# Reordered start-up loads: the input activations arrive in four column pieces, the first weight tile is loaded ahead of them, and its high/low split is done earlier

A Trainium2 kernel in raw Bass, reviewed for correctness before it was run.

## The reference

~~~python
import jax, jax.numpy as jnp
from jax import lax
import numpy as np
D_MODEL = 1024
BATCH = 1
SEQ = 512
DEPTH = 2
DEC_BATCH = 8
DEC_SEQ = 8
PAST_LEN = 1024
PAGE_SIZE = 128
HEAD_DIM = 64
MIX_WIDTH = D_MODEL
H_A = (MIX_WIDTH // 2) // HEAD_DIM
D_A = H_A * HEAD_DIM
D_B = MIX_WIDTH - D_A
G_B = 8
DG_B = D_B // G_B
H_C = (MIX_WIDTH // 2) // HEAD_DIM
D_C = H_C * HEAD_DIM
D_D = MIX_WIDTH - D_C
CHUNK = 128
QBLOCK = 128
CONV_W = 3
D_FF = 4 * D_MODEL
N_EVEN = (DEPTH + 1) // 2
N_ODD = DEPTH // 2
EPS = 1e-6
FORGET_BIAS = 2.0
EVEN_WIDTHS = (D_A, D_A, D_A, H_A, D_B, D_B)
ODD_WIDTHS = (D_C, D_C, D_C, D_D, D_D, D_D)
kernel_name = "fox_sgu_stickbreak_shortconv_decoder_step"
def _split(p, widths):
    parts, start = [], 0
    for w in widths:
        parts.append(p[..., start:start + w])
        start += w
    return parts
def rms_norm(x, g):
    xf = x.astype(jnp.float32)
    y = xf * lax.rsqrt(jnp.mean(xf * xf, axis=-1, keepdims=True) + EPS) * g.astype(jnp.float32)
    return y.astype(x.dtype)
def layer_norm(x, g, b):
    xf = x.astype(jnp.float32)
    mu = jnp.mean(xf, axis=-1, keepdims=True)
    xc = xf - mu
    var = jnp.mean(xc * xc, axis=-1, keepdims=True)
    y = xc * lax.rsqrt(var + EPS) * g.astype(jnp.float32) + b.astype(jnp.float32)
    return y.astype(x.dtype)
def gather_pages(cache, page_table):
    g = cache[page_table]
    return g.reshape((g.shape[0], g.shape[1] * g.shape[2]) + g.shape[3:])
def sweep_query_blocks(fn, q_args, qpos):
    t = qpos.shape[0]
    nb = t // QBLOCK
    blocks = tuple(jnp.moveaxis(a.reshape((a.shape[0], nb, QBLOCK) + a.shape[2:]), 1, 0) for a in q_args)
    out = lax.map(lambda args: fn(*args[0], args[1]), (blocks, qpos.reshape(nb, QBLOCK)))
    out = jnp.moveaxis(out, 0, 1)
    return out.reshape((out.shape[0], t) + out.shape[3:])
def fox_attend(q, fq, qpos, k, fk, v, kpos):
    s = jnp.einsum("bqhd,bkhd->bhqk", q, k, preferred_element_type=jnp.float32) * (HEAD_DIM ** -0.5)
    s = s + jnp.swapaxes(fq, 1, 2)[..., :, None] - jnp.swapaxes(fk, 1, 2)[..., None, :]
    s = jnp.where(kpos[None, :] <= qpos[:, None], s, -jnp.inf)
    p = jax.nn.softmax(s, axis=-1)
    return jnp.einsum("bhqk,bkhd->bqhd", p.astype(v.dtype), v)
def sb_attend(q, qpos, k, v, kpos):
    z = jnp.einsum("bqhd,bkhd->bhqk", q, k, preferred_element_type=jnp.float32) * (HEAD_DIM ** -0.5)
    mask = kpos[None, :] < qpos[:, None]
    log_keep = jnp.where(mask, jax.nn.log_sigmoid(-z), 0.0)
    later = lax.cumsum(log_keep, axis=3, reverse=True) - log_keep
    a = jnp.where(mask, jnp.exp(jax.nn.log_sigmoid(z) + later), 0.0)
    return jnp.einsum("bhqk,bkhd->bqhd", a.astype(v.dtype), v)
def sgu_spatial(vn, w_s, b_s):
    b, t, _ = vn.shape
    nc = -(-t // CHUNK)
    vp = jnp.pad(vn, ((0, 0), (0, nc * CHUNK - t), (0, 0))).reshape(b, nc, CHUNK, G_B, DG_B)
    mixed = jnp.einsum("gts,bcsgd->bctgd", jnp.tril(w_s), vp) + b_s.T[None, None, :, :, None]
    return mixed.reshape(b, nc * CHUNK, D_B)[:, :t]
def even_mixer(h, w_in, b_forget, sgu_g, sgu_b, w_s, b_s, w_out, past):
    b, t, _ = h.shape
    q, k, v, f_logit, u_g, v_g = _split(h @ w_in, EVEN_WIDTHS)
    q = q.reshape(b, t, H_A, HEAD_DIM)
    k = k.reshape(b, t, H_A, HEAD_DIM)
    v = v.reshape(b, t, H_A, HEAD_DIM)
    logf = jax.nn.log_sigmoid(f_logit.astype(jnp.float32) + b_forget.astype(jnp.float32))
    if past is None:
        kpos = jnp.arange(t)
        qpos = kpos
        k_all, v_all, logf_all = k, v, logf
    else:
        pk, pv, plogf = past
        n_past = pk.shape[1]
        qpos = n_past + jnp.arange(t)
        kpos = jnp.arange(n_past + t)
        k_all = jnp.concatenate([pk.astype(k.dtype), k], axis=1)
        v_all = jnp.concatenate([pv.astype(v.dtype), v], axis=1)
        logf_all = jnp.concatenate([plogf.astype(jnp.float32), logf], axis=1)
    F = jnp.cumsum(logf_all, axis=1)
    Fq = F[:, -t:]
    if past is None:
        a = sweep_query_blocks(lambda qb, fb, pb: fox_attend(qb, fb, pb, k_all, F, v_all, kpos), (q, Fq), qpos)
    else:
        a = fox_attend(q, Fq, qpos, k_all, F, v_all, kpos)
    vn = layer_norm(v_g, sgu_g, sgu_b)
    out_b = u_g * sgu_spatial(vn, w_s, b_s)
    y = jnp.concatenate([a.reshape(b, t, D_A), out_b], axis=-1) @ w_out
    return y, (k, v, logf, vn)
def odd_mixer(h, w_in, conv_w, w_out, past):
    b, t, _ = h.shape
    q, k, v, gate_b, gate_c, h_in = _split(h @ w_in, ODD_WIDTHS)
    q = q.reshape(b, t, H_C, HEAD_DIM)
    k = k.reshape(b, t, H_C, HEAD_DIM)
    v = v.reshape(b, t, H_C, HEAD_DIM)
    u = gate_c * h_in
    if past is None:
        prev = jnp.zeros((b, CONV_W - 1, D_D), u.dtype)
        kpos = jnp.arange(t)
        qpos = kpos
        k_all, v_all = k, v
    else:
        pk, pv, prev = past
        n_past = pk.shape[1]
        qpos = n_past + jnp.arange(t)
        kpos = jnp.arange(n_past + t)
        k_all = jnp.concatenate([pk.astype(k.dtype), k], axis=1)
        v_all = jnp.concatenate([pv.astype(v.dtype), v], axis=1)
    u_ext = jnp.concatenate([prev.astype(u.dtype), u], axis=1)
    conv = conv_w[0] * u_ext[:, 0:t]
    for j in range(1, CONV_W):
        conv = conv + conv_w[j] * u_ext[:, j:j + t]
    out_d = gate_b * conv
    new_conv = u_ext[:, -(CONV_W - 1):]
    if past is None:
        a = sweep_query_blocks(lambda qb, pb: sb_attend(qb, pb, k_all, v_all, kpos), (q,), qpos)
    else:
        a = sb_attend(q, qpos, k_all, v_all, kpos)
    y = jnp.concatenate([a.reshape(b, t, D_C), out_d], axis=-1) @ w_out
    return y, (k, v, new_conv)
def trunk(x, g_mix, g_mlp, g_final, w_up, w_down, w_in_even, b_forget, sgu_g, sgu_b, w_spatial, b_spatial,
          w_out_even, w_in_odd, conv_w, w_out_odd, cache):
    even_rows, odd_rows = [], []
    for layer in range(DEPTH):
        i = layer // 2
        h = rms_norm(x, g_mix[layer])
        if layer % 2 == 0:
            past = None
            if cache is not None:
                pt = cache[0]
                past = (gather_pages(cache[1][i], pt), gather_pages(cache[2][i], pt), gather_pages(cache[3][i], pt))
            mix, rows = even_mixer(h, w_in_even[i], b_forget[i], sgu_g[i], sgu_b[i], w_spatial[i], b_spatial[i],
                                   w_out_even[i], past)
            even_rows.append(rows)
        else:
            past = None
            if cache is not None:
                pt = cache[0]
                past = (gather_pages(cache[4][i], pt), gather_pages(cache[5][i], pt), cache[6][i])
            mix, rows = odd_mixer(h, w_in_odd[i], conv_w[i], w_out_odd[i], past)
            odd_rows.append(rows)
        x = x + mix
        h = rms_norm(x, g_mlp[layer])
        x = x + jnp.square(jax.nn.relu(h @ w_up[layer])) @ w_down[layer]
    y = rms_norm(x, g_final)
    even_new = [jnp.stack(r, axis=0) for r in zip(*even_rows)]
    odd_new = [jnp.stack(r, axis=0) for r in zip(*odd_rows)]
    return y, even_new, odd_new
def setup_inputs(seed: int = 0) -> dict:
    key = jax.random.key(seed)
    ks = jax.random.split(key, 26)
    f32 = jnp.float32
    n_pages = PAST_LEN // PAGE_SIZE
    n_used = DEC_BATCH * n_pages
    n_pool = n_used + max(1, n_used // 4)
    def nrm(k, shape, scale):
        return jax.random.normal(k, shape, f32) * scale
    x_prompt = nrm(ks[0], (BATCH, SEQ, D_MODEL), 1.0)
    x_sample = nrm(ks[1], (DEC_BATCH, DEC_SEQ, D_MODEL), 1.0)
    cache_fox_k = nrm(ks[2], (N_EVEN, n_pool, PAGE_SIZE, H_A, HEAD_DIM), 1.0)
    cache_fox_v = nrm(ks[3], (N_EVEN, n_pool, PAGE_SIZE, H_A, HEAD_DIM), 1.0)
    cache_fox_logf = jax.nn.log_sigmoid(FORGET_BIAS + nrm(ks[4], (N_EVEN, n_pool, PAGE_SIZE, H_A), 1.0))
    cache_sb_k = nrm(ks[5], (N_ODD, n_pool, PAGE_SIZE, H_C, HEAD_DIM), 1.0)
    cache_sb_v = nrm(ks[6], (N_ODD, n_pool, PAGE_SIZE, H_C, HEAD_DIM), 1.0)
    state_conv = nrm(ks[7], (N_ODD, DEC_BATCH, CONV_W - 1, D_D), 1.0)
    page_table = jax.random.permutation(ks[8], n_pool)[:n_used].reshape(DEC_BATCH, n_pages).astype(jnp.int32)
    g_mix = 1.0 + nrm(ks[9], (DEPTH, D_MODEL), 0.02)
    g_mlp = 1.0 + nrm(ks[10], (DEPTH, D_MODEL), 0.02)
    g_final = 1.0 + nrm(ks[11], (D_MODEL,), 0.02)
    w_up = nrm(ks[12], (DEPTH, D_MODEL, D_FF), D_MODEL ** -0.5)
    w_down = nrm(ks[13], (DEPTH, D_FF, D_MODEL), D_FF ** -0.5)
    w_in_even = nrm(ks[14], (N_EVEN, D_MODEL, sum(EVEN_WIDTHS)), D_MODEL ** -0.5)
    b_forget = FORGET_BIAS + nrm(ks[15], (N_EVEN, H_A), 0.1)
    sgu_g = 1.0 + nrm(ks[16], (N_EVEN, D_B), 0.02)
    sgu_b = nrm(ks[17], (N_EVEN, D_B), 0.02)
    w_spatial = nrm(ks[18], (N_EVEN, G_B, CHUNK, CHUNK), CHUNK ** -0.5)
    b_spatial = 1.0 + nrm(ks[19], (N_EVEN, G_B, CHUNK), 0.02)
    w_out_even = nrm(ks[20], (N_EVEN, MIX_WIDTH, D_MODEL), MIX_WIDTH ** -0.5)
    w_in_odd = nrm(ks[21], (N_ODD, D_MODEL, sum(ODD_WIDTHS)), D_MODEL ** -0.5)
    conv_w = nrm(ks[22], (N_ODD, CONV_W, D_D), CONV_W ** -0.5)
    w_out_odd = nrm(ks[23], (N_ODD, MIX_WIDTH, D_MODEL), MIX_WIDTH ** -0.5)
    return {
        "x_prompt": x_prompt, "x_sample": x_sample,
        "cache_fox_k": cache_fox_k, "cache_fox_v": cache_fox_v, "cache_fox_logf": cache_fox_logf,
        "cache_sb_k": cache_sb_k, "cache_sb_v": cache_sb_v, "state_conv": state_conv,
        "page_table": page_table,
        "g_mix": g_mix, "g_mlp": g_mlp, "g_final": g_final, "w_up": w_up, "w_down": w_down,
        "w_in_even": w_in_even, "b_forget": b_forget, "sgu_g": sgu_g, "sgu_b": sgu_b,
        "w_spatial": w_spatial, "b_spatial": b_spatial, "w_out_even": w_out_even,
        "w_in_odd": w_in_odd, "conv_w": conv_w, "w_out_odd": w_out_odd,
    }
def reference(x_prompt, x_sample, cache_fox_k, cache_fox_v, cache_fox_logf, cache_sb_k, cache_sb_v, state_conv,
              page_table, g_mix, g_mlp, g_final, w_up, w_down, w_in_even, b_forget, sgu_g, sgu_b, w_spatial,
              b_spatial, w_out_even, w_in_odd, conv_w, w_out_odd):
    y_prompt, p_even, p_odd = trunk(x_prompt, g_mix, g_mlp, g_final, w_up, w_down, w_in_even, b_forget, sgu_g,
                                    sgu_b, w_spatial, b_spatial, w_out_even, w_in_odd, conv_w, w_out_odd, None)
    cache = (page_table, cache_fox_k, cache_fox_v, cache_fox_logf, cache_sb_k, cache_sb_v, state_conv)
    y_sample, s_even, s_odd = trunk(x_sample, g_mix, g_mlp, g_final, w_up, w_down, w_in_even, b_forget, sgu_g,
                                    sgu_b, w_spatial, b_spatial, w_out_even, w_in_odd, conv_w, w_out_odd, cache)
    p_fox_k, p_fox_v, p_fox_logf, _ = p_even
    p_sb_k, p_sb_v, p_conv = p_odd
    s_fox_k, s_fox_v, s_fox_logf, s_sgu_v = s_even
    s_sb_k, s_sb_v, s_conv = s_odd
    return (y_prompt, y_sample, p_fox_k, p_fox_v, p_fox_logf, p_sb_k, p_sb_v, p_conv,
            s_fox_k, s_fox_v, s_fox_logf, s_sb_k, s_sb_v, s_conv, s_sgu_v)
_drawn_inputs = setup_inputs
def setup_inputs(seed=0):
    import zlib
    import numpy as np
    out = dict(_drawn_inputs(seed))
    spreads = {}
    factors = {'g_final': 22.334,
     'sgu_g': 7.794,
     'sgu_b': 8.298,
     'b_spatial': 3.165,
     'cache_fox_logf': 2.995,
     'g_mlp': 3.9,
     'cache_sb_k': 8.0,
     'cache_sb_v': 4.917,
     'state_conv': 4.119}
    for name, (base, spread) in spreads.items():
        noise = np.random.default_rng([zlib.crc32(name.encode()), seed]).standard_normal(out[name].shape)
        drawn = base * np.exp(spread * noise) if base else spread * noise
        out[name] = __import__('jax').numpy.asarray(drawn.astype(out[name].dtype))
    for name, factor in factors.items():
        out[name] = (out[name] * factor).astype(out[name].dtype)
    return out
~~~

## The kernel before

This version passed the check below.

Parts that the change does not touch are left out, as marked.

~~~python
import concourse.bass as bass
from concourse import mybir
from contextlib import ExitStack
def trunk(nc, x_prompt, x_sample, cache_fox_k, cache_fox_v, cache_fox_logf, cache_sb_k, cache_sb_v, state_conv,
          page_table, g_mix, g_mlp, g_final, w_up, w_down, w_in_even, b_forget, sgu_g, sgu_b, w_spatial,
          b_spatial, w_out_even, w_in_odd, conv_w, w_out_odd,
          y_prompt, y_sample, p_fox_k, p_fox_v, p_fox_logf, p_sb_k, p_sb_v, p_conv,
          s_fox_k, s_fox_v, s_fox_logf, s_sb_k, s_sb_v, s_conv, s_sgu_v):
    F32, F32R, I32 = mybir.dt.float32, mybir.dt.float32r, mybir.dt.int32
    ALU, ACT, AX = mybir.AluOpType, mybir.ActivationFunctionType, mybir.AxisListType
    ds = bass.ds
    P = 128
    NP = x_prompt.shape[1]
    NB, NT = x_sample.shape[0], x_sample.shape[1]
    NS = NB * NT
    T = NP + NS
    TH = T // 2
    DM = x_prompt.shape[2]
    KT = DM // P
    TT = NP // P
    NH, HD = cache_fox_k.shape[3], cache_fox_k.shape[4]
    DA = NH * HD
    CT = DA // P
    POOL = cache_fox_k.shape[1]
    PG = page_table.shape[1]
    FG = w_up.shape[2] // DM
    GB = w_spatial.shape[1]
    QS = float(HD) ** -0.5
    EPS = 1e-6
    NEG = -1e30
    HT = NH * NT
    NCV = conv_w.shape[1]
# ... lines 33 to 37 left out
    G_END = G_MLP1 + 2 * FG * KT
    ctx = ExitStack()
    with ctx:
# ... lines 41 to 49 left out
        X = place("X", [P, KT, T], F32)
        h_addr = at[0]
        HH = place("HH", [P, KT, T], F32R)
        HL = place("HL", [P, KT, T], F32R)
        Y = place("Y", [P, KT, T], F32, h_addr)
        WR = [place(f"WR{i}", [P, KT, P], F32) for i in range(2)]
        WH = [place(f"WH{i}", [P, KT, P], F32R) for i in range(2)]
        WL = [place(f"WL{i}", [P, KT, P], F32R) for i in range(2)]
        r_addr = at[0]
        R = place("R", [P, T], F32)
        SQS = place("SQS", [P, T], F32)
        TMP = place("TMP", [P, 2, T], F32)
# ... lines 62 to 76 left out
        vec = place("vec", [P, n_vec], F32)
        pages = place("pages", [1, NB * PG], I32)
        bf = place("bf", [P, NH], F32)
        lf_addr = at[0]
        LF = place("LF", [P, 4, TT + 1, NH], F32)
# ... lines 82 to 94 left out
        YN = place("YN", [P, TT + 1, DM], F32, h2_addr)
        XN = place("XN", [P, TT + 1, DM], F32, arena)
        at[0] = arena
        PA = place("PA", [P, 3 * CT, T], F32)
        vn_addr = at[0]
        VN = place("VN", [P, TT + 1, DA], F32)
        kr_addr = at[0]
        KR = place("KR", [P, 4, DA], F32)
# ... lines 103 to 106 left out
        VR = place("VR", [P, PG, DA], F32)
# ... lines 108 to 111 left out
        WSN = place("WSN", [P, GB, P], F32, vr_addr)
        WST = place("WST", [P, GB, P], F32, vr_addr + 4096)
        g_row = place("g_row", [P, DA], F32, vr_addr + 8192)
        b_row = place("b_row", [P, DA], F32, vr_addr + 10240)
        bs_row = place("bs_row", [P, CT, P], F32, vr_addr + 12288)
        WBD = place("WBD", [NS, GB, NB, NT], F32, vr_addr + 14336)
        scratch = at[0]
        NPAIR = NB // 2
        KTB = place("KTB", [P, 2, CT, 4 * P], F32)
        pt_addr = at[0]
        PT = place("PT", [P, 2, 13, P], F32)
        Pd = place("Pd", [P, PG * P], F32)
        RD = place("RD", [P, P], F32)
        PTN = place("PTN", [NS, CT, 2, 2 * NT], F32)
        side_addr = at[0]
        DR = place("DR", [P, PG * P], F32R)
        FR = place("FR", [P, NP], F32R)
        RES = place("RES", [P, CT, T], F32)
        UE = place("UE", [P, 2 + NP], F32, side_addr)
        SE = place("SE", [P, CT, NB, 2 + NT], F32, side_addr + 2080)
        tail = place("tail", [P, CT, 2 + 2 * NB], F32, side_addr + 3360)
        tail_n = place("tail_n", [2 + 2 * NB, DA], F32, side_addr + 3648)
        prev_n = tail_n
        PB = place("PB", [P, CT, T], F32, scratch)
        GN = place("GN", [P, TT + 1, DA], F32, scratch + CT * T * 4)
        wf_addr = scratch + CT * T * 4 + (TT + 1) * DA * 4
        WF = place("WF", [P, KT, P], F32, wf_addr)
        WFH = place("WFH", [P, KT, P], F32R, wf_addr + KT * P * 4)
        WFL = place("WFL", [P, KT, P], F32R, wf_addr + 2 * KT * P * 4)
        FT = place("FT", [NH, T], F32, wf_addr + 3 * KT * P * 4)
        kn_addr = side_addr - (TT + 1) * DA * 4
        KN = place("KN", [P, TT + 1, DA], F32, kn_addr)
        DD = place("DD", [P, PG, 2, NB * NH], F32, kn_addr - 4096)
        v_addr = arena + 2 * CT * T * 4
        set_addr = scratch + 1024
        WR.append(place("WR3", [P, KT, P], F32, set_addr))
        WH.append(place("WH3", [P, KT, P], F32R, set_addr + KT * P * 4))
        WL.append(place("WL3", [P, KT, P], F32R, set_addr + 2 * KT * P * 4))
        PTS = place("PTS", [P, PG, CT, 3, 2 * NT], F32, v_addr)
        MSK = place("MSK", [NS, NPAIR, P], F32, v_addr)
        FP = place("FP", [P, TT, P], F32, v_addr + 2048)
        QB = place("QB", [P, CT, NPAIR, 3, 2 * NT], F32, v_addr + 6144)
        PICK = place("PICK", [P, NPAIR, P], F32R, past_addr)
        PP = place("PP", [P, 2, 2, NP], F32, r_addr)
        SN = place("SN", [P, NPAIR, NS], F32, r_addr + 8192)
        BP = [ctx.enter_context(nc.psum_tensor(f"BP{i}", [P, 1024], F32)) for i in range(2)]
        BD = ctx.enter_context(nc.psum_tensor("BD", [P, 1024], F32))
        BK = ctx.enter_context(nc.psum_tensor("BK", [P, 512], F32))
        BU = ctx.enter_context(nc.psum_tensor("BU", [P, 512], F32))
        B = [BP[0][:, 0:512], BP[0][:, 512:1024], BP[1][:, 0:512], BP[1][:, 512:1024],
             BD[:, 0:512], BD[:, 512:1024], BK[:, :], BU[:, :]]
        B4, B5, B6, B7 = B[4:]
        S = {}
        def sems(*names):
            for n in names:
                S[n] = ctx.enter_context(nc.semaphore(n))
        sems("w_loaded0", "w_loaded1", "w_loaded2", "w_high", "w_low", "unit_done", "evac_dve",
             "vec_in", "x_in0", "x_in1", "vec_set", "small_in", "lfp_in", "sgu_in", "state_in", "pt_in", "wf_in",
             "consts", "ident_set", "zeroed", "vec_turned", "x_turned", "x_copied", "squared",
             "sum_step", "rms_sum", "rms_mean", "rms_ln", "rms_scale", "norm_high", "norm_low",
             "lf_turned", "lf_copied", "lf_suffix_step", "lf_suffixed", "lf_tail", "d_past",
             "wf_high", "wf_low", "f_logits", "f_copied", "f_turned", "f_biased", "f_abs", "f_exp", "f_ln", "f_logf", "F_sums", "F_set",
             "up_relu", "relu_squared", "ff_high",
             "ws_turned", "ws_masked", "rep_done", "bd_set", "ln_step", "ln_var", "ln_scale", "ln_done", "mixed", "sgu_step", "side_scaled",
             "half_done", "half_out", "side_high", "side_low", "state_turned", "se_set", "conv_step",
             "tail_set", "tail_turned", "tail_copied",
             "y_turned", "y_copied", "y_scaled", "stored", "stored_y", "stored_kn")
        for L in range(2):
            sems(f"nat_turned{L}", f"nat_dve{L}", f"nat_act{L}",
                 *[f"k_in{L}_{i}" for i in range(4)], *[f"v_in{L}_{i}" for i in range(2)])
        sems("k_turned", "kt_act", "kt_dve", "qb_zeroed", "queries_set", "pts_zeroed", "new_scores", "new_top",
             "fox_set", "fox_turned", "fox_high", "fox_low", "twin_set",
             "scores", "row_top", "row_exp", "row_scale", "weights", "w_turned", "pt_act", "pt_second",
             "sb_part", "sb_ln", "sb_step", "sb_shift",
             "av", "av_out", "o_high", "o_low", "page_scores", "sample_top_part", "sample_top", "sample_weights", "sample_sum", "sample_scale",
             "dsb_part", "dsb_ln", "dsb_step", "dsb_shift",
             "new_softplus", "new_step", "new_weights",
             "ws_blocks", "pts_act", "pts_dve", "ptn_set", "v_used", "rd_set", "rd_turned", "os_set", "os_high", "os_low", "sqs_zeroed",
             "stored_v")
        NORM_G = [0, 2 * KT, KT, 3 * KT, 4 * KT]
        CONV_V = 5 * KT
        def unit_loop(eng, body, g0, n, lead=None, i0=0):
            first = 2 if lead else 0
            for u in range(first):
                body(g0 + u, i0 + u, u, "next", None if u else lead)
            with eng.Fori(0, (n - first) // 2) as it:
# ... lines 198 to 203 left out
        FCOL = 3 * DA
        cache_k = [cache_fox_k, cache_sb_k]
        cache_v = [cache_fox_v, cache_sb_v]
        MLP_ORDER = [("up", 0), ("up", 1), ("down", 0), ("up", 2), ("down", 1), ("up", 3), ("down", 2), ("down", 3)]
        G_IN, G_OUT, G_MLP = [G_IN0, G_IN1], [G_OUT0, G_OUT1], [G_MLP0, G_MLP1]
# ... lines 209 to 211 left out
        G_QKV = [G_IN[L] + n_first[L] for L in range(2)]
        G_SIDE = [G_QKV[L] + 3 * CT for L in range(2)]
        NG = TT + 1
        NAT = [[("g", i) for i in range(TT + 1)] + [("k", i) for i in range(TT + 1)] + [("v", i) for i in range(TT + 1)],
# ... lines 216 to 231 left out
        N_STORES = 3 + 2
        NGRP = NB * PG // 4
        NTASK = CT * TT
        SLOTS = NTASK + 4
# ... lines 236 to 261 left out
                return [(k, 0), (k, 1)]
            return [(6 + (k - 6) // 2, k % 2)] if k < 18 else []
        def first_slot(L, j):
            return j if j < 6 else 2 * j - 6
        def half_count(L, j, h):
            return 2 * j + h
        def side_col(L, j):
            return FCOL + (NH + j * P if L == 0 else (CT * (1, 2, 0)[j % 3] + j // 3) * P)
        SIDE_OUT = [{1: (0, 1), 2: (2, 3)}, {18: (0, 1, 2, 3)}]
        ATT_OUT = [{11: (0,), 13: (1,), 17: (2,), 19: (3,)}, {19: (0, 1, 2, 3)}]
        def width(m):
            return (m % TT + 1) * P
        def pair_bank(m):
            return BP[m % 2][:, :].rearrange("p (e n) -> p e n", e=2)[:, :, 0:width(m)]
        def pair_rows(m):
            return PP[:, m % 2, :, 0:width(m)]
        def pt_blocks(m, e):
            i = m % TT
            return PT[:, e, i:i + 3 * i + 1:3, :]
        def turned_blocks(m, e):
            return BP[m % 2][:, e * NP:e * NP + width(m)].rearrange("p (j q) -> p j q", q=P)
        ST_TOP, ST_SUM, ST_REC = 0, 4, 8
        ST_PART, ST_NTOP, ST_DTOP, ST_DSUM, ST_NSUM, ST_DREC, ST_TOTAL = 12, 16, 20, 24, 28, 32, 36
        def stat(col, n=1):
            return small[:, col:col + n]
        block = ctx.enter_context(nc.Block())
        @block.sync
        def _(sp):
            def load_x(h):
                cols = slice(h * DA, (h + 1) * DA)
                sp.dma_start(XN[:, 0:TT, cols], x_prompt[0][:, cols].rearrange("(i p) d -> p i d", p=P)).then_inc(S[f"x_in{h}"], 16)
                sp.dma_start(XN[0:NS, TT, cols], x_sample.rearrange("b t d -> (b t) d")[:, cols]).then_inc(S[f"x_in{h}"], 16)
            def load_first(g):
                c0 = FCOL + NH + CT * P + g * P
                sp.dma_start(WR[g][:, :, :], in_v[0][:, :, c0:c0 + P]).then_inc(S[f"w_loaded{g}"], 16)
            load_x(0)
            sp.dma_start(pages[0:1, :], page_table.rearrange("(o a) b -> o (a b)", o=1)).then_inc(S["pt_in"], 16)
            sp.dma_start(vec_rows[0:2 * KT, :], g_mix.rearrange("l (k p) -> (l k) p", p=P)).then_inc(S["vec_in"], 16)
            sp.dma_start(vec_rows[2 * KT:4 * KT, :], g_mlp.rearrange("l (k p) -> (l k) p", p=P)).then_inc(S["vec_in"], 16)
            sp.dma_start(vec_rows[4 * KT:5 * KT, :], g_final.rearrange("(k p) -> k p", p=P)).then_inc(S["vec_in"], 16)
            sp.dma_start(vec_rows[5 * KT:n_vec, :], conv_w[0].rearrange("w (k p) -> (w k) p", p=P)).then_inc(S["vec_in"], 16)
            load_first(0)
            load_first(1)
            load_x(1)
            load_first(2)
            sp.dma_start(bf[:, :], b_forget[0:1, :].partition_broadcast(P)).then_inc(S["small_in"], 16)
            sp.dma_start(WSN[:, :, :], w_spatial[0].rearrange("g t s -> t g s")).then_inc(S["sgu_in"], 16)
            sp.dma_start(g_row[:, :], sgu_g[0:1, :].partition_broadcast(P)).then_inc(S["sgu_in"], 16)
            sp.dma_start(b_row[:, :], sgu_b[0:1, :].partition_broadcast(P)).then_inc(S["sgu_in"], 16)
            for g8 in range(GB):
                sp.dma_start(bs_row[HD * (g8 % 2):HD * (g8 % 2) + HD, g8 // 2, :],
                             b_spatial[0, g8:g8 + 1, :].partition_broadcast(HD)).then_inc(S["sgu_in"], 16)
            def load_weights(view, col0):
                def body(g, i, u, more=None):
                    sp.wait_ge(S["w_low"], g + 1)
                    sp.dma_start(WR[u][:, :, :], view[:, :, ds(i * P + col0, P)]).then_inc(S[f"w_loaded{u}"], 16)
                return body
            for L in range(2):
                if L == 0:
                    load_weights(in_v[0], FCOL + NH + CT * P + 3 * P)(3, 0, 1, None)
                    sp.dma_start(WF[:, :, :], in_v[0][:, :, FCOL:FCOL + P]).then_inc(S["wf_in"], 16)
                else:
                    for u in range(2):
                        load_weights(in_v[1], 0)(G_IN[1] + u, u, u, None)
                def load_side(j):
                    g = G_SIDE[L] + j
                    sp.wait_ge(S["w_low"], g + 1)
                    sp.dma_start(WR[g % 2][:, :, :], in_v[L][:, :, side_col(L, j):side_col(L, j) + P]).then_inc(S[f"w_loaded{g % 2}"], 16)
                def load_k(n):
                    v = sp.value_load(pages[0:1, k_page(L, n):k_page(L, n) + 1], min_val=0, max_val=POOL - 1)
                    t = NB * PG * L + n
                    if t >= 4:
# ... lines 334 to 336 left out
                def load_v(p, g):
# ... lines 338 to 342 left out
                    for jj in range(4):
                        q = v_page(L, p, g, jj)
                        v = sp.value_load(pages[0:1, q:q + 1], min_val=0, max_val=POOL - 1)
                        sp.dma_start(v_tile(g, jj), cache_v[L][0][ds(v, 1)].rearrange("o p h d -> (o p) (h d)")
                                     ).then_inc(S[f"v_in{L}_{g % 2}"], 16)
# ... lines 348 to 400 left out
        def _(pool):
# ... lines 402 to 420 left out
            sel(out=seq_same[:], in_=seq_same[:], compare_op=ALU.is_ge, fill=0.0, base=NT - 1, pattern=[[NT, NB]], channel_multiplier=-1)
            for t, cmp, rows, base, fill in ((seq_upto, ALU.is_ge, slice(0, NS), 0, 0.0), (seq_upto, ALU.is_ge, slice(NS, P), 0, 0.0),
                                             (seq_neg_causal, ALU.is_ge, slice(0, NS), 0, NEG), (seq_neg_strict, ALU.is_gt, slice(0, NS), 0, NEG)):
                step(sel(out=t[rows], in_=t[rows], compare_op=ALU.is_ge, fill=fill, base=base, pattern=[[-NT, NB], [0, NT]], channel_multiplier=1))
                step(sel(out=t[rows], in_=t[rows], compare_op=cmp, fill=fill, base=base, pattern=[[NT, NB], [1, NT]], channel_multiplier=-1))
            g.drain().then_inc(S["consts"], 1)
            pool.wait_ge(S["pt_in"], 16)
            for q in range(NB * PG):
                v = pool.value_load(pages[0:1, q:q + 1], min_val=0, max_val=POOL - 1)
                pool.dma_start(lf_raw[q:q + 1, :, :], cache_fox_logf[0][ds(v, 1)]).then_inc(S["lfp_in"], 16)
            for L in range(2):
                tk_p, tk_s = ((p_fox_k, s_fox_k), (p_sb_k, s_sb_k))[L]
# ... lines 433 to 439 left out
                else:
                    pool.wait_ge(S["unit_done"], G_IN1 + 1)
                    pool.dma_start(prev_n[0:2 * NB, :], state_conv[0].rearrange("b r d -> (b r) d")).then_inc(S["state_in"], 16)
                pool.wait_ge(S[f"nat_dve{L}"], nat_counts(L, "k")[0])
                pool.wait_ge(S[f"nat_act{L}"], nat_counts(L, "k")[1])
# ... lines 445 to 468 left out
        def _(act):
            A = nc.scalar.activation
            nc.scalar.preload_act_table_set("natural_log_exp_and_others")
            def cut_high(g):
                u = third_set(g) or g % 2
                if third_set(g):
# ... lines 475 to 481 left out
            def next_high(g, u, more):
                if more == "second":
                    cut_high(g + 2)
                if more != "next":
                    return
# ... lines 487 to 501 left out
                    if z < 4 or i < KT - 1:
                        A(dst[:, i, :], X[:, i, :], ACT.Copy, scale=gain).then_inc(S["norm_high"], 1)
                    A(TMP[:, u, :], X[:, i, :], ACT.Square).then_inc(S["squared"], 1)
                    if z == 4 and i == KT - 1:
                        A(dst[:, i, :], X[:, i, :], ACT.Copy, scale=gain).then_inc(S["norm_high"], 1)
                return body
            def evac_up(L, grp):
                m0 = L * FG * KT + grp * KT
                def body(g, i, u, more, mid=None):
                    next_high(g, u, more)
                    if mid:
                        mid()
                    act.wait_ge(S["up_relu"], i + (m0 + 1))
                    A(TMP[:, u, :], TMP[:, u, :], ACT.Square).then_inc(S["relu_squared"], 1)
                    act.wait_ge(S["relu_squared"], i + (m0 + 1))
                    A(ffH[grp % 2][:, ds(i, 1), :], TMP[:, u, :], ACT.Copy).then_inc(S["ff_high"], 1)
                return body
            def root(z):
                r = R1 if z == 2 else R
                act.wait_ge(S["rms_mean"], z + 1)
                A(r[:], r[:], ACT.Ln).then_inc(S["rms_ln"], 1)
                act.wait_ge(S["rms_ln"], z + 1)
                A(r[:], r[:], ACT.Exp, scale=-0.5).then_inc(S["rms_scale"], 1)
            def square_first(k):
                act.wait_ge(S["x_copied"], k + 1)
                if k >= 2:
                    act.wait_ge(S["sum_step"], k - 1)
                A(TMP[:, k % 2, :], X[:, k, :], ACT.Square).then_inc(S["squared"], 1)
            act.wait_ge(S["vec_set"], 1)
            for k in range(KT):
                gain = vec[:, NORM_G[0] + k:NORM_G[0] + k + 1]
                act.wait_ge(S["x_copied"], k + 1)
                A(HH[:, k, :], X[:, k, :], ACT.Copy, scale=gain).then_inc(S["norm_high"], 1)
                if k == 1:
                    cut_high(0)
                    cut_high(1)
            cut_high(2)
            for k in range(KT):
                square_first(k)
            cut_high(3)
            root(0)
            for L in range(2):
                def copy_natural(n0, n1):
                    for n in range(n0, n1):
                        if n % 2 == 1:
                            kind, i = NAT[L][n]
                            act.wait_ge(S[f"nat_turned{L}"], n + 1)
                            rows = P if i < TT else NS
                            A(nat_dst(kind, i), nat_bank(L, n)[0:rows, :], ACT.Copy).then_inc(S[f"nat_act{L}"], 1)
                if L == 0:
                    cut_high(4)
                    unit_loop(act, only_high, G_QKV[0], 2)
                    copy_natural(0, NG)
                    unit_loop(act, only_high, G_QKV[0] + 2, 2)
                    act.wait_ge(S["ln_var"], 1)
                    rstd = small[:, 50:50 + TT + 1]
                    A(rstd, rstd, ACT.Ln).then_inc(S["ln_scale"], 1)
                    act.wait_ge(S["ln_scale"], 1)
                    A(rstd, rstd, ACT.Exp, scale=-0.5).then_inc(S["ln_scale"], 1)
                    act.wait_ge(S["wf_in"], 16)
                    A(WFH[:], WF[:], ACT.Copy).then_inc(S["wf_high"], 1)
                    unit_loop(act, only_high, G_QKV[0] + 4, 6)
                    act.wait_ge(S["lf_turned"], 1)
# ... lines 565 to 575 left out
                    unit_loop(act, only_high, G_SIDE[0] + 2, 2)
                    cut_high(G_OUT[0] + 1)
                    act.wait_ge(S["stored"], 16 * 3)
                else:
# ... lines 580 to 669 left out
                def next_weights(k):
                    for j, h in halves_of(L, k):
                        if h == 0:
                            cut_high(G_SIDE[L] + j + 1)
                def outputs(k):
                    for c in SIDE_OUT[L].get(k, ()):
# ... lines 676 to 734 left out
                if L == 1:
                    cut_high(G_OUT[1] + 1)
                cut_high(G_OUT[L] + 2)
                for i in range(KT):
                    if i == 1:
                        cut_high(G_OUT[L] + 3)
                    lift(1 + 2 * L)(G_OUT[L] + i, i, i % 2, "next" if i > 2 else None)
                g = G_MLP[L]
# ... lines 743 to 759 left out
        def _(dve):
            V = nc.vector
            dve.sem_inc(S["evac_dve"], 2)
            dve.sem_inc(S["w_low"], 2)
            def cut_low(g, u):
                dve.wait_ge(S["w_high"], g + 1)
                V.tensor_tensor(WL[u][:], WR[u][:], WH[u][:].bitcast(F32), ALU.subtract).then_inc(S["w_low"], 1)
            def next_low(g, u, more):
                if more == "second":
                    cut_low(g + 2, u)
                if more == "next":
                    cut_low(g + 1, 1 - u)
            def evac_in(tile_of, r, scale=None):
                def body(g, i, u, more, mid=None, bank=None):
# ... lines 774 to 817 left out
            def evac_up(L, grp):
                m0 = L * FG * KT + grp * KT
                def body(g, i, u, more, mid=None):
                    next_low(g, u, more)
                    if mid:
                        mid()
                    dve.wait_ge(S["unit_done"], g + 2)
                    for h in range(2):
                        s = slice(h * TH, (h + 1) * TH)
                        last = V.scalar_tensor_tensor(TMP[:, u, s], B[2 * u + h][:, 0:TH], 0.0, R[:, s], ALU.max, ALU.mult)
                    last.then_inc(S["up_relu"], 1)
                    dve.wait_ge(S["ff_high"], i + (m0 + 1))
                    V.tensor_tensor(ffL[grp % 2][:, ds(i, 1), :], TMP[:, u, :].unsqueeze(1),
                                    ffH[grp % 2][:, ds(i, 1), :].bitcast(F32), ALU.subtract).then_inc(S["evac_dve"], 1)
                return body
            def mean(z):
                r = R1 if z == 2 else R
                dve.wait_ge(S["rms_sum"], z + 1)
                for bank, b0, t0, n in rms_parts(z):
                    last = V.tensor_scalar(r[:, t0:t0 + n], B[bank][:, b0:b0 + n], 1.0 / DM, EPS, ALU.mult, ALU.add)
                last.then_inc(S["rms_mean"], 1)
                V.memset(SQS[:], 0.0)
            def mean_then_root(z):
                mean(z)
                dve.wait_ge(S["rms_scale"], z + 1)
            dve.wait_ge(S["vec_turned"], 1)
            V.tensor_copy(vec[:], B[0][:, 0:n_vec]).then_inc(S["vec_set"], 1)
            dve.wait_ge(S["vec_set"], 1)
            def copy_x(k):
                dve.wait_ge(S["x_turned"], k + 1)
                V.tensor_copy(X[:, k, 0:NP], B[4 + 2 * (k % 2)][:, :])
                V.tensor_copy(X[:, k, NP:T], B[5 + 2 * (k % 2)][:, 0:NS]).then_inc(S["x_copied"], 1)
            copy_x(0)
            for k in range(KT):
                if k == 1:
                    cut_low(0, 0)
                    cut_low(1, 1)
                if k + 1 < KT:
                    copy_x(k + 1)
                lift_low(0, k, (HH, HL), X)
            cut_low(2, 2)
            for k in range(KT):
                if k == 0:
                    dve.wait_ge(S["squared"], 1)
                    V.tensor_copy(SQS[:], TMP[:, 0, :]).then_inc(S["sum_step"], 1)
                else:
                    dve.wait_ge(S["sum_step"], k)
                    add_square(0, k)
            cut_low(3, 1)
            dve.wait_ge(S["consts"], 1)
            V.tensor_copy(ident_r[:], ident[:])
            V.tensor_copy(neg_r[0][:], neg_causal[:])
            V.tensor_copy(neg_r[1][:], neg_strict[:])
            V.tensor_tensor(twin[:], ident[:, 0:NS], ident[:, NS:P], ALU.add).then_inc(S["twin_set"], 1)
            mean_then_root(0)
            for g in range(4):
                if g == 3:
                    cut_low(4, 0)
                evac_in(pb_tile, R)(g, g, g % 2, None, bank=2 * g)
            for L in range(2):
                def copy_natural(n0, n1):
                    for n in range(n0, n1):
                        if n % 2 == 0:
                            kind, i = NAT[L][n]
                            dve.wait_ge(S[f"nat_turned{L}"], n + 1)
# ... lines 883 to 897 left out
                def forget_bias():
                    dve.wait_ge(S["f_turned"], 1)
                    dve.wait_ge(S["small_in"], 16)
                    V.tensor_tensor(LF[:, 0], B[6][:, 0:(TT + 1) * NH].rearrange("p (i h) -> p i h", h=NH),
                                    bf[:].unsqueeze(1).broadcast_to([P, TT + 1, NH]), ALU.add).then_inc(S["f_biased"], 1)
# ... lines 903 to 929 left out
                def ln_gain():
                    dve.wait_ge(S["ln_step"], 3)
                    dve.wait_ge(S["sgu_in"], 16 * (3 + GB))
                    for i, rows in tiles:
                        last = V.scalar_tensor_tensor(GN[0:rows, i, :], GN[0:rows, i, :], small[0:rows, 2 * i:2 * i + 1], g_row[0:rows, :],
# ... lines 935 to 1000 left out
                def queries():
# ... lines 1002 to 1013 left out
                    for e in range(2):
                        r = slice(HD * e, HD * e + HD)
                        q = PA[r, 0:CT, NP:T].rearrange("r c (p s t) -> r c p s t", s=2, t=NT)
                        for s in range(2):
# ... lines 1018 to 1181 left out
                def sample_out(p):
                    dve.wait_ge(S["rd_turned"], NPAIR * L + p + 1)
                    for e in range(2):
                        r = slice(HD * e, HD * e + HD)
                        last = V.tensor_copy(PA[r, 0:CT, NP + 2 * NT * p:NP + 2 * NT * (p + 1)].rearrange("r c (s t) -> r c s t", s=2),
                                             B5[r, 2 * P:3 * P].rearrange("r (c s h t) -> r h c s t", c=CT, s=2, h=2)[:, e])
                    last.then_inc(S["os_set"], 1)
                queries()
                if L == 0:
                    gate_unit(2)
                    fox_rows_set()
                    gate_unit(3)
                    cut_low(G_OUT[0] + 1, 1)
                dve.wait_ge(S["stored_kn"], 32 * (L + 1))
                def next_weights(k):
                    for j, h in halves_of(L, k):
                        if h == 0:
                            cut_low(G_SIDE[L] + j + 1, (j + 1) % 2)
                for k in range(SLOTS):
                    p, o = k // 4 - 1, k % 4
# ... lines 1202 to 1260 left out
                if L == 1:
                    cut_low(G_OUT[1] + 1, 1)
                cut_low(G_OUT[L] + 2, 3)
                if L == 1:
                    dve.sem_inc(S["evac_dve"], n_side[1])
                V.memset(SQS[:], 0.0).then_inc(S["sqs_zeroed"], 1)
                dve.wait_ge(S["sqs_zeroed"], L + 1)
                for i in range(KT):
                    if i == 1:
                        cut_low(G_OUT[L] + 3, 1)
                    evac_lift(1 + 2 * L)(G_OUT[L] + i, i, i % 2, "next" if i > 2 else None, bank=4 if i == 2 else None)
                dve.wait_ge(S["stored_v"], 32 * (L + 1))
# ... lines 1273 to 1293 left out
        def _(pe):
            M = nc.tensor.matmul
            TR = nc.tensor.transpose
# ... lines 1297 to 1308 left out
                                last = M(B[b + h][:, 0:TH], w[w0][:, k, :], x[:, k, h * TH:(h + 1) * TH],
                                         start=(k == 0 and n == 0), stop=(k == KT - 1 and n == 2))
                    last.then_inc(S["unit_done"], 1)
                return body
            def pair_chunk(k, m):
                for u in range(2):
                    for n, (w, x) in enumerate(((WH, HH), (WH, HL), (WL, HH))):
                        for h in range(2):
                            last = M(B[2 * u + h][:, 0:TH], w[u][:, k, :], x[:, k, h * TH:(h + 1) * TH],
                                     start=(m == 0 and n == 0), stop=(m == KT - 1 and n == 2))
                    if m == KT - 1:
                        last.then_inc(S["unit_done"], 1)
            def first_pair(g, order, wait):
                pe.wait_ge(S["w_low"], g + 4)
                pe.wait_ge(S["evac_dve"], g + 2)
                for m, k in enumerate(order):
                    wait(k)
                    pair_chunk(k, m)
            def rms(z):
                pe.wait_ge(S["sum_step"], (z + 1) * KT)
                for bank, b0, t0, n in rms_parts(z):
                    last = M(B[bank][:, b0:b0 + n], ones[:], SQS[:, t0:t0 + n], start=True, stop=True)
                last.then_inc(S["rms_sum"], 1)
            pe.wait_ge(S["ident_set"], 1)
            pe.wait_ge(S["vec_in"], 64)
            TR(B[0][:, 0:n_vec], vec_rows[:], ident[0:n_vec, 0:n_vec]).then_inc(S["vec_turned"], 1)
            for k in range(KT + 2):
                if k < KT:
                    if k % CT == 0:
                        pe.wait_ge(S[f"x_in{k // CT}"], 32)
                    if k >= 2:
                        pe.wait_ge(S["x_copied"], k - 1)
                    for i in range(TT):
                        TR(B[4 + 2 * (k % 2)][:, i * P:(i + 1) * P], XN[:, i, k * P:(k + 1) * P], ident[:])
                    TR(B[5 + 2 * (k % 2)][:, 0:NS], XN[0:NS, TT, k * P:(k + 1) * P], ident[0:NS, 0:NS]).then_inc(S["x_turned"], 1)
                if k == 2:
                    pe.wait_ge(S["vec_set"], 1)
                    pe.wait_ge(S["w_low"], 4)
                if k >= 2:
                    pe.wait_ge(S["norm_low"], k - 1)
                    pair_chunk(k - 2, k - 2)
            unit(HH, HL)(2, 2, 0, wset=2, bank=4)
            pe.wait_ge(S["consts"], 1)
            rms(0)
            unit(HH, HL)(3, 3, 1, bank=6)
            for L in range(2):
                def natural(n0, n1, apart):
                    for n in range(n0, n1):
                        if n >= n0 + apart:
                            pe.wait_ge(S[f"nat_dve{L}" if n % 2 == 0 else f"nat_act{L}"], (n - apart) // 2 + 1)
                        kind, i = NAT[L][n]
                        for c in range(CT):
                            src = nat_src(kind, c, i)
                            rows = P if i < TT else NS
                            last = TR(nat_bank(L, n)[0:rows, c * P:(c + 1) * P], src, ident[:])
                        last.then_inc(S[f"nat_turned{L}"], 1)
                if L == 0:
                    def mix(c):
                        if c >= 2:
                            pe.wait_ge(S["sgu_step"], c - 1)
                        for e in range(2):
                            g = 2 * c + e
                            r = slice(HD * e, HD * e + HD)
                            for i in range(TT):
                                M(B[4 + 2 * (c % 2)][r, i * P:(i + 1) * P], GN[:, i, g * HD:(g + 1) * HD], WST[:, g, :], start=True, stop=True)
# ... lines 1374 to 1376 left out
                    def past_rows():
                        pe.wait_ge(S["lfp_in"], 16 * NB * PG)
                        pe.wait_ge(S["sgu_step"], CT)
                        for h in range(NH):
# ... lines 1381 to 1412 left out
                    natural(0, NG, 2)
                    pe.wait_ge(S["sgu_in"], 16 * (3 + GB))
                    for g in range(GB):
                        last = TR(B[6 + g // 4][:, (g % 4) * P:(g % 4 + 1) * P], WSN[:, g, :], ident[:])
# ... lines 1417 to 1442 left out
                else:
# ... lines 1444 to 1446 left out
                    pe.wait_ge(S["rms_mean"], 3)
                    pe.wait_ge(S["state_in"], 16)
                    for c in range(CT):
                        last = TR(B[4][:, c * 2 * NB:(c + 1) * 2 * NB], prev_n[0:2 * NB, c * P:(c + 1) * P], ident[0:2 * NB, 0:2 * NB])
# ... lines 1451 to 1485 left out
                def scores(m):
# ... lines 1487 to 1497 left out
                    for e in range(2):
                        r = slice(HD * e, HD * e + HD)
                        M(bank[:, e * NP:e * NP + n], PA[r, c, i * P:(i + 1) * P], PA[r, CT + c, 0:n], start=True, stop=False)
                    if L == 0:
# ... lines 1502 to 1681 left out
_INS = ["x_prompt", "x_sample", "cache_fox_k", "cache_fox_v", "cache_fox_logf", "cache_sb_k", "cache_sb_v", "state_conv",
        "page_table", "g_mix", "g_mlp", "g_final", "w_up", "w_down", "w_in_even", "b_forget", "sgu_g", "sgu_b",
        "w_spatial", "b_spatial", "w_out_even", "w_in_odd", "conv_w", "w_out_odd"]
_OUTS = [(1, 512, 1024), (8, 8, 1024), (1, 1, 512, 8, 64), (1, 1, 512, 8, 64), (1, 1, 512, 8), (1, 1, 512, 8, 64),
         (1, 1, 512, 8, 64), (1, 1, 2, 512), (1, 8, 8, 8, 64), (1, 8, 8, 8, 64), (1, 8, 8, 8), (1, 8, 8, 8, 64),
         (1, 8, 8, 8, 64), (1, 8, 2, 512), (1, 8, 8, 512)]
def kernel(**inputs):
# ... lines 1689 to 1694 left out
    for name in _INS:
        a = _np.ascontiguousarray(inputs[name])
        arrays[f"in_{name}_dram"] = a
        args.append(nc.dram_tensor(f"in_{name}_dram", a.shape, _mybir.dt.from_np(a.dtype), kind="ExternalInput").ap())
    for i, shape in enumerate(_OUTS):
        args.append(nc.dram_tensor(f"out_{i}_dram", shape, _mybir.dt.float32, kind="ExternalOutput").ap())
# ... lines 1701 to 1704 left out
~~~

## The change

The change shortens the kernel's start. The input is loaded in four pieces of 256 columns, each with its own semaphore, so that the transposes can begin once a quarter of it has landed. The first weight tile is issued before the input and is split into its high and low parts while the input is still on its way. The page table, which is needed only later, moves behind the input loads.

~~~diff
--- before.py
+++ after.py
@@ -165,9 +165,9 @@
         def sems(*names):
             for n in names:
                 S[n] = ctx.enter_context(nc.semaphore(n))
         sems("w_loaded0", "w_loaded1", "w_loaded2", "w_high", "w_low", "unit_done", "evac_dve",
-             "vec_in", "x_in0", "x_in1", "vec_set", "small_in", "lfp_in", "sgu_in", "state_in", "pt_in", "wf_in",
+             "vec_in", *[f"x_in{n}" for n in range(KT // 2)], "vec_set", "small_in", "lfp_in", "sgu_in", "state_in", "pt_in", "wf_in",
              "consts", "ident_set", "zeroed", "vec_turned", "x_turned", "x_copied", "squared",
              "sum_step", "rms_sum", "rms_mean", "rms_ln", "rms_scale", "norm_high", "norm_low",
              "lf_turned", "lf_copied", "lf_suffix_step", "lf_suffixed", "lf_tail", "d_past",
              "wf_high", "wf_low", "f_logits", "f_copied", "f_turned", "f_biased", "f_abs", "f_exp", "f_ln", "f_logf", "F_sums", "F_set",
@@ -286,24 +286,25 @@
             return small[:, col:col + n]
         block = ctx.enter_context(nc.Block())
         @block.sync
         def _(sp):
-            def load_x(h):
-                cols = slice(h * DA, (h + 1) * DA)
-                sp.dma_start(XN[:, 0:TT, cols], x_prompt[0][:, cols].rearrange("(i p) d -> p i d", p=P)).then_inc(S[f"x_in{h}"], 16)
-                sp.dma_start(XN[0:NS, TT, cols], x_sample.rearrange("b t d -> (b t) d")[:, cols]).then_inc(S[f"x_in{h}"], 16)
+            def load_x(n):
+                cols = slice(n * 2 * P, (n + 1) * 2 * P)
+                sp.dma_start(XN[:, 0:TT, cols], x_prompt[0][:, cols].rearrange("(i p) d -> p i d", p=P)).then_inc(S[f"x_in{n}"], 16)
+                sp.dma_start(XN[0:NS, TT, cols], x_sample.rearrange("b t d -> (b t) d")[:, cols]).then_inc(S[f"x_in{n}"], 16)
             def load_first(g):
                 c0 = FCOL + NH + CT * P + g * P
                 sp.dma_start(WR[g][:, :, :], in_v[0][:, :, c0:c0 + P]).then_inc(S[f"w_loaded{g}"], 16)
+            load_first(0)
             load_x(0)
-            sp.dma_start(pages[0:1, :], page_table.rearrange("(o a) b -> o (a b)", o=1)).then_inc(S["pt_in"], 16)
             sp.dma_start(vec_rows[0:2 * KT, :], g_mix.rearrange("l (k p) -> (l k) p", p=P)).then_inc(S["vec_in"], 16)
             sp.dma_start(vec_rows[2 * KT:4 * KT, :], g_mlp.rearrange("l (k p) -> (l k) p", p=P)).then_inc(S["vec_in"], 16)
             sp.dma_start(vec_rows[4 * KT:5 * KT, :], g_final.rearrange("(k p) -> k p", p=P)).then_inc(S["vec_in"], 16)
             sp.dma_start(vec_rows[5 * KT:n_vec, :], conv_w[0].rearrange("w (k p) -> (w k) p", p=P)).then_inc(S["vec_in"], 16)
-            load_first(0)
             load_first(1)
-            load_x(1)
+            for n in range(1, KT // 2):
+                load_x(n)
+            sp.dma_start(pages[0:1, :], page_table.rearrange("(o a) b -> o (a b)", o=1)).then_inc(S["pt_in"], 16)
             load_first(2)
             sp.dma_start(bf[:, :], b_forget[0:1, :].partition_broadcast(P)).then_inc(S["small_in"], 16)
             sp.dma_start(WSN[:, :, :], w_spatial[0].rearrange("g t s -> t g s")).then_inc(S["sgu_in"], 16)
             sp.dma_start(g_row[:, :], sgu_g[0:1, :].partition_broadcast(P)).then_inc(S["sgu_in"], 16)
@@ -526,15 +527,15 @@
                 act.wait_ge(S["x_copied"], k + 1)
                 if k >= 2:
                     act.wait_ge(S["sum_step"], k - 1)
                 A(TMP[:, k % 2, :], X[:, k, :], ACT.Square).then_inc(S["squared"], 1)
+            cut_high(0)
             act.wait_ge(S["vec_set"], 1)
             for k in range(KT):
                 gain = vec[:, NORM_G[0] + k:NORM_G[0] + k + 1]
                 act.wait_ge(S["x_copied"], k + 1)
                 A(HH[:, k, :], X[:, k, :], ACT.Copy, scale=gain).then_inc(S["norm_high"], 1)
-                if k == 1:
-                    cut_high(0)
+                if k == 0:
                     cut_high(1)
             cut_high(2)
             for k in range(KT):
                 square_first(k)
@@ -846,13 +847,12 @@
             def copy_x(k):
                 dve.wait_ge(S["x_turned"], k + 1)
                 V.tensor_copy(X[:, k, 0:NP], B[4 + 2 * (k % 2)][:, :])
                 V.tensor_copy(X[:, k, NP:T], B[5 + 2 * (k % 2)][:, 0:NS]).then_inc(S["x_copied"], 1)
+            cut_low(0, 0)
             copy_x(0)
+            cut_low(1, 1)
             for k in range(KT):
-                if k == 1:
-                    cut_low(0, 0)
-                    cut_low(1, 1)
                 if k + 1 < KT:
                     copy_x(k + 1)
                 lift_low(0, k, (HH, HL), X)
             cut_low(2, 2)
@@ -1333,10 +1333,10 @@
             pe.wait_ge(S["vec_in"], 64)
             TR(B[0][:, 0:n_vec], vec_rows[:], ident[0:n_vec, 0:n_vec]).then_inc(S["vec_turned"], 1)
             for k in range(KT + 2):
                 if k < KT:
-                    if k % CT == 0:
-                        pe.wait_ge(S[f"x_in{k // CT}"], 32)
+                    if k % 2 == 0:
+                        pe.wait_ge(S[f"x_in{k // 2}"], 32)
                     if k >= 2:
                         pe.wait_ge(S["x_copied"], k - 1)
                     for i in range(TT):
                         TR(B[4 + 2 * (k % 2)][:, i * P:(i + 1) * P], XN[:, i, k * P:(k + 1) * P], ident[:])
~~~

## The check

The check is the build for the chip, then a run in the instruction-level simulator with its race detector on. The run must end, and the outputs must be finite and agree with the reference within bounds. The ways it can end:

A. it passes
B. a data race: two accesses to the same memory (SBUF, PSUM or DRAM) that nothing orders, a PSUM bank conflict among them
C. a semaphore race: a wait that different increments can meet, or an increment or clear that is not ordered with a wait and can change what the wait sees
D. deadlock or hang: instructions wait on each other for ever, whether the build finds the cycle, the simulator stops, or the run times out
E. NaN or inf turns up in an output or on the way
F. wrong values: finite, but they differ from the reference by more than the check allows
G. a read of memory that was never written or still holds another tile's data, or an access out of bounds
H. the build refuses the kernel: no space, an operand or instruction that the hardware rules do not allow, or a check of the builder such as low-precision accumulation
I. the chip stops the program with an error

## The review, before the run

Sizes used: DM = 1024, P = 128, KT = 8, CT = 4, TT = 4, NS = 64, T = 576.

**Input pieces.** `load_x(n)` writes columns 256n to 256n+255 of `XN`, and n runs over 0 and `range(1, KT // 2)`, so over 0..3. That covers all 1024 columns once. The semaphore list creates `x_in0` to `x_in3`.

Each piece is two DMAs of 16, and PE waits for the full 32 at even k on `x_in{k // 2}`. Tiles k and k+1 occupy columns 128k to 128k+255, which is exactly piece k//2. No partial count of a shared semaphore is waited on. Rows 64..127 of `XN[:, TT]` stay unwritten, but the transpose reads only `XN[0:NS, TT, ...]`.

**Deadlock among ACT, DVE and PE at the start.**
- ACT runs `cut_high(0)` before `vec_set`. The call needs the first weight load, which SP issues first with no wait in front of it. Nothing that produces that load depends on ACT.
- DVE waits for `vec_turned`, sets `vec`, then runs `cut_low(0, 0)`, which needs `w_high` >= 1. ACT has already supplied that.
- `copy_x(0)` needs `x_turned` >= 1. PE has no `x_copied` wait for k = 0 or 1.
- `cut_low(1, 1)` needs `w_high` >= 2. ACT reaches `cut_high(1)` after the k = 0 copy, which needs only `x_copied` >= 1. DVE gave that one instruction earlier. Had `cut_high(1)` stayed after k == 1, ACT would have needed `x_copied` >= 2 while DVE stood in `cut_low(1, 1)`. The move to `k == 0` avoids that cycle.
- At k = 2, PE needs `x_copied` >= 1, `x_in1` >= 32, `vec_set`, `w_low` >= 4 and `norm_low` >= 1. `w_low` starts at 2 and the two cuts bring it to 4. DVE then runs `copy_x(1)`, for which `x_turned` >= 2 is already met, and `lift_low(0, 0, ...)`, which gives `norm_low` = 1. From there the loop runs as before.

**Weight buffers.** The order of cuts remains 0, 1, 2, 3 on both engines, so `w_high` and `w_low` mean the same at every value. The g = 3 load into `WR[1]` waits for `w_low` >= 4, so `cut_low(1, 1)` has finished with it, and `cut_high(1)` precedes that through `w_high`. `WR[0]`, `WH[0]` and `WL[0]` have no earlier user in the shown code. The set at `scratch + 1024` (`WR3`) lies beyond `PA` and therefore beyond the 20480 bytes of `XN`.

**PSUM.** The vector transpose uses `B[0]`. `pair_chunk` enters banks 0..3 only after `vec_set`. Input transposes alternate banks 4/5 and 6/7, and reuse waits for `x_copied` >= k-1. The cuts touch SBUF only.

**Page table.** Only its issue position moves. Pool still has `pool.wait_ge(S["pt_in"], 16)` before `value_load`. No wait of SP on `pt_in` is shown, and the Trainium skill's page "DMA: Bandwidth & Descriptors" says issue order on one queue does not order completion. Whatever wait made the earlier version clean still orders it.

**Hidden uses of `x_in0` or `x_in1`.** Each now covers a quarter instead of a half. The shown reader is PE. Later overwriting of `XN` follows PE's reads and DVE's `x_copied`, so it does not rest on the load semaphore.

**Same-engine order.** `lift_low` reads `X` after DVE wrote it. The path goes through `x_copied` to ACT and back by `norm_high`, unchanged. `cut_low` waits on ACT's `w_high` before reading `WH`.

**Build and numerics.** The listed semaphores rise from 151 to 153, against 256 in hardware. The slices keep the previous rearrangement with 1 KiB contiguous runs. Arithmetic and accumulation order are unchanged.

The place that deserves the least trust is ACT's early `cut_high(0)`. It now writes `WH[0]` before the `vec_set` wait, and it would matter only if an unshown early buffer such as `vec_rows` shared that address. The shown placements give `WH` a region of its own.

A 94%, B 2%, C 1%, D 1%, E 0.3%, F 0.4%, G 0.5%, H 0.6%, I 0.2%.

Forecast: A

## The result

The version passed the check. It also gave the right result on a Trainium2 chip.

## Which parts matter

Each of these was run through the same check:

- the change without its part at lines 290 to 293 (from `def load_x(h):`) of the kernel before: was refused by the build ("IndexError: slice (Some(1024), Some(1536), None) for dimension 2 is out of range [0, 1024] for [128, 5, 1024] /   line 1701, in kernel: trunk(nc, *args) /   line 288, in trunk: @block.sync")
- the change without its part at lines 297 to 305 (from `load_x(0)`) of the kernel before: deadlocked ("DeadlockException: Deadlock detected! / simulate(): machine quiescent with 21 timeline(s) still parked — deadlock: /   core 0 I-175: parked on SemWait { wait: SyncWait { sync_type: semaphore, id: 104, ant_name: Some("w_low"), wait_mode: sem_ge_imm, wait_value: Some(5), wait_reg: None }, receive_overhead_ns: 0 }")
- the change without its part at lines 850 to 1338 (from `copy_x(0)`) of the kernel before: failed with a data race ("RaceCondition: Single-core race (core 0) / READ(XN_91) without proper synchronization with prior op WRITE(XN_91) that updates x_in1 to 16, but this READ only waited on x_in1 >= 0. The prior op is SDMA packets on HWDGE queue of SP (qSPDynamicHW) engines 0,1,2,3,4,5,6,7,8,9,10,11,12,13,14,15 (#8 on engine 0). / Prior Instruction I-150 :  SP DMACopy out=[dt.float32@XN_91_set+256:[[5120, 128], [1024, 4], [1, 256]]] in=[dt.float32@in_x_prompt_dram_set+256:[[1024, 128], [131072, 4], [1, 256]]] queue=qSPDynamicHW mode=Copy oob_is_err=True cce_op=AluOpType.bypas")

## Why

The change is one regrouping seen from four engines. SP cuts the input into pieces, PE waits for pieces, and ACT and DVE split the first weight tiles at new places. It holds because the four sides fit each other.

**Piece size and piece count.** With DM = 1024 and P = 128, `cols = slice(n * 2 * P, (n + 1) * 2 * P)` gives 256 columns, and n = 0..3 covers 0 to 1023 once. With the old `load_x(h)` kept, n = 2 asked for columns 1024 to 1536, and the build refused exactly that slice.

With the old issue order kept, only `load_x(0)` and `load_x(1)` run, so nothing increments `x_in2`. By the code, PE stops at k = 4 on `pe.wait_ge(S[f"x_in{k // 2}"], 32)`. DVE is then in its loop at k = 3, inside `copy_x(4)`, waiting for a fifth `x_turned`. `cut_low(2, 2)`, which would raise `w_low` from 4 to 5, stands after that loop. The printed waiter, parked on `w_low` >= 5, waits for that cut. The tool printed one of 21 parked timelines. That the root is the missing piece is read from the code.

**PE's wait.** Tiles k and k+1 lie in piece k // 2, and the wait sits at every even k. Each piece has two DMAs of 16 on its own semaphore, so 32 is the full count. With the DVE and PE parts left in their old form, PE waits at k = 0 and k = 4 only, and k = 2 reads columns from 256 on with no wait on `x_in1`. The detector reported that: a read of `XN` against the write at offset 256 that "only waited on x_in1 >= 0".

**The cuts.** In the new order, ACT runs `cut_high(0)` before the `vec_set` wait, then the k = 0 copy, then `cut_high(1)`. DVE runs `cut_low(0, 0)`, `copy_x(0)`, `cut_low(1, 1)`, and only then `copy_x(1)`. So DVE stands in `cut_low(1, 1)`, waiting for `w_high` >= 2, while ACT needs only `x_copied` >= 1, which `copy_x(0)` has given. PE's `pe.wait_ge(S["w_low"], 4)` at k = 2 is met by the initial 2 plus these two cuts.

Two small slips would close a cycle here. If `cut_high(1)` had stayed at k == 1, ACT would first wait for `x_copied` >= 2, and `copy_x(1)` stands behind `cut_low(1, 1)` on DVE. If `cut_high(0)` had stayed in the loop, DVE's first cut would wait for ACT, while ACT waited for `copy_x(0)`, which stands behind that cut. Both are not run.

**Weight tiles.** The cuts keep the order 0, 1, 2, 3 on both engines, so each value of `w_high` and `w_low` names the same tile as before. The reload of `WR[1]` for g = 3 still waits for `w_low` >= 4.

**Page table.** Its load moved behind the input. Pool still waits with `pool.wait_ge(S["pt_in"], 16)` before its first `value_load`, and a later arrival delays that wait. No wait of SP on `pt_in` before it reads `pages` is printed.

**What is not settled.** No run separates the ACT part, or the DVE part from the PE part, so the cut order rests on the code and the clean pass. No timing is shown, so whether the start became shorter is open.

## On a chip

The version gave the right result on a Trainium2 chip, but that does not cover every order in which the SDMA engines may finish. The Trainium skill's page "DMA: Bandwidth & Descriptors" says only the full count means that all data has landed; the code meets this with one semaphore per piece and a wait for both DMAs' 32.

## The review in hindsight

The forecast was right. The deciding step was "Tiles k and k+1 occupy columns 128k to 128k+255, which is exactly piece k//2": the run with the old PE wait failed with a race on `XN` at just that boundary. The count of pieces, "That covers all 1024 columns once", is backed by the refused build and the deadlock. The traced cycle around `cut_high(1)` agrees with the code but is not run.

Two weak spots remain. The least trust went to an address overlap of `WH[0]`; the clean pass shows no sign of one, and no partial run tests it. The semaphore count of 153 is right, but the comparison with 256 does not show where numbering begins. The deadlock message gives `w_low`, the fifth name, id 104; if ids run on in order, the last is 252 and the room left is far smaller. That the ids run on is not shown.

## What to carry to other kernels

When a load is cut into more pieces, check three things with numbers together: the slice bounds of the last piece, that every piece is issued, and that the consumer waits at every piece boundary. In the runs above, leaving out one of these gave a refused build, a deadlock and a data race respectively. Give each piece its own semaphore and wait for the sum of all its DMAs, since a DMA's intermediate count does not say which bytes have landed.
